# A change to a kernel

A Trainium2 kernel in Tile. Each change is traced through the code before it is run; then its result is given, and at the end why.

## The inputs

From the reference program:

~~~python
D_MODEL = 1024
BATCH = 1
SEQ = 256
DEPTH = 1
MLA_HEADS = 8
MLA_NOPE = 64
MLA_ROPE = 32
MLA_QK = MLA_NOPE + MLA_ROPE
MLA_V = 64
MLA_W = MLA_HEADS * MLA_V
MLA_Q_RANK = 256
MLA_KV_RANK = 128
ROPE_THETA = 10000.0
Q_BLOCK = 128
RWKV_HEADS = 8
RWKV_N = 64
RWKV_W = RWKV_HEADS * RWKV_N
DECAY_LORA = 64
AAA_LORA = 64
GATE_LORA = 128
MIX_W = MLA_W + RWKV_W
MLA_IN = MLA_Q_RANK + MLA_KV_RANK + MLA_ROPE
RWKV_IN = 3 * RWKV_W + DECAY_LORA + AAA_LORA + GATE_LORA
IN_W = MLA_IN + RWKV_IN
N_GROUPS = 4
EXPERTS_PER_GROUP = 8
N_EXPERTS = N_GROUPS * EXPERTS_PER_GROUP
TOP_K = 2
D_EXPERT = 256
NORM_EPS = 1e-6
LNX_EPS = 64e-5
DEPTH_2 = 2
D_PLE = 256
D_POOL = 512
D_CONV = D_MODEL - D_POOL
POOL_WINDOWS = (2, 4, 8, 16)
N_POOL_GROUPS = len(POOL_WINDOWS)
POOL_GROUP_DIM = D_POOL // N_POOL_GROUPS
CONV_WIDTH = 31
D_IN_PROJ = D_POOL + 2 * D_CONV
D_FF_DENSE = 2816
N_EXPERTS_2 = 8
D_FF_EXPERT = 3584
N_DENSE = (DEPTH_2 + 1) // 2
N_MOE = DEPTH_2 // 2
LN_EPS = 1e-5
def setup_inputs(seed=0):
    out = dict(first_inputs(seed))
    for name, value in second_inputs(seed + 1).items():
        if name != "x":
            out[name + "_2"] = value
    return out
def setup_inputs(seed=0):
    import zlib
    import numpy as np
    out = dict(_drawn_inputs(seed))
    spreads = {}
    factors = {'g_cq': 39.512,
     'rw_k_k': 44.671,
     'rw_k_a': 3.895,
     'rw_lnx_g': 7.944,
     'rw_lnx_b': 34.814,
     'b_group': 39.959,
     'b_expert': 22.173,
     'pool_scale_2': 5.848,
     'conv_b_2': 6.229,
     'conv_ln_g_2': 21.887,
     'conv_ln_b_2': 24.998,
     'g_kn': 16.512,
     'g_ckv': 3.293,
     'g_qn': 3.153,
     'g_mla_out': 6.902,
     'g_ffn': 4.526}
    for name, (base, spread) in spreads.items():
        noise = np.random.default_rng([zlib.crc32(name.encode()), seed]).standard_normal(out[name].shape)
        drawn = base * np.exp(spread * noise) if base else spread * noise
        out[name] = __import__('jax').numpy.asarray(drawn.astype(out[name].dtype))
    for name, factor in factors.items():
        out[name] = (out[name] * factor).astype(out[name].dtype)
    return out
~~~

## The kernel

This version passes the check below. Parts that the changes do not touch are left out, as marked.

~~~python
import math
from contextlib import ExitStack
import concourse.bass as bass
import concourse.tile as tile
from concourse import mybir
from concourse.masks import make_identity
F32 = mybir.dt.float32
F32R = mybir.dt.float32r
I32 = mybir.dt.int32
U32 = mybir.dt.uint32
AF = mybir.ActivationFunctionType
ALU = mybir.AluOpType
AX = mybir.AxisListType
PSUM = bass.MemoryType.PSUM
ADD, SUB, MUL = ALU.add, ALU.subtract, ALU.mult
MAX, MIN, EQ = ALU.max, ALU.min, ALU.is_equal
P = 128
D = 1024
KC = D // P
NT = 2
TOK = 256
# ... lines 22 to 27 left out
class Kern:
# ... lines 29 to 35 left out
    def psum(self, ctx, bufs=8, name="ps"):
        return ctx.enter_context(self.tc.tile_pool(name=name, bufs=bufs, space=PSUM))
    def ps(self, pool=None):
        return (pool or self.ps_pool).tile([P, 512], F32, tag="ps", name=self.nm("ps"))
# ... lines 40 to 49 left out
        self.one = self.c([P, 1])
        nc.vector.memset(self.one, 1.0)
        self.ident = self.c([P, P])
# ... lines 53 to 58 left out
    def stream_pools(self, ctx, raw=6, split=3, side="left"):
        tc = self.tc
        self.raw = ctx.enter_context(tc.tile_pool(name="raw", bufs=raw, reuse_waits="tile", side=side))
        self.spl = ctx.enter_context(tc.tile_pool(name="spl", bufs=split, reuse_waits="tile", side=side))
    def load(self, src, kc, n, room=None, queue=None, parts=1):
        r = self.t(self.raw, [P, kc, n], F32, tag="raw") if room is None else room.rearrange("p (k n) -> p k n", k=kc)
        for i in range(parts):
            o = (slice(None), slice(i * kc // parts, (i + 1) * kc // parts))
            self.loaded = (queue or self.nc.sync).dma_start(r[o], src.rearrange("(k p) n -> p k n", p=P)[o]).ins
        return r
    def split(self, src, shape=None, hi=None, lo=None, parts=1, engine=None):
        nc = self.nc
        if hi is None:
            shape = shape or list(src.shape)
            hi = self.t(self.spl, shape, F32R, tag="whi")
            lo = self.t(self.spl, shape, F32R, tag="wlo")
        parts = min(parts, src.shape[1]) if len(src.shape) > 2 else 1
        n = src.shape[1] // parts
        for i in range(parts):
            o = (slice(None), slice(i * n, (i + 1) * n))
            self.last = [nc.scalar.activation(hi[o], src[o], AF.Copy).ins,
                         (engine or nc.vector).tensor_tensor(lo[o], src[o], hi[o], op=SUB).ins]
        return hi, lo
    def behind(self, after):
        ctx = ExitStack()
        for i in after or ():
            ctx.enter_context(self.tc.issue_after(i))
        return ctx
    def mm3(self, out, a, b, first, last):
# ... lines 88 to 90 left out
        return mm(out, a[1], b[0], start=False, stop=last).ins
    def warm(self, func, after=None):
# ... lines 93 to 95 left out
    def columns(self, pool, items, tmp):
# ... lines 97 to 99 left out
        for name, ap in items:
            n = ap.shape[0]
            if rows + n > P:
                groups.append((group, rows))
                group, rows = [], 0
            group.append((name, ap, rows, n))
            rows += n
        groups.append((group, rows))
        for group, rows in groups:
            st = self.t(tmp, [P, P], F32, tag="colst", bufs=3)
# ... lines 110 to 112 left out
            nc.tensor.transpose(ps[:, :rows], st[:rows, :], self.ident[:rows, :rows])
# ... lines 114 to 118 left out
    def rstd(self, pool, ss, n, eps, shape=None):
# ... lines 120 to 123 left out
        self.root = nc.scalar.activation(v, v, AF.Sqrt).ins
        return v
    def transpose_rows(self, rows, hi, lo, col=None, bias=None, full=None):
        nc = self.nc
        for c in range(KC):
            ps = self.ps()
            for t in range(NT):
                nc.tensor.transpose(ps[:, t * P:(t + 1) * P], rows[t][:, c * P:(c + 1) * P], self.ident)
# ... lines 132 to 135 left out
            else:
                g = col[:, c:c + 1]
                nc.scalar.activation(hi[:, c, :], s, AF.Copy, scale=g)
                nc.vector.scalar_tensor_tensor(lo[:, c, :], s, g, hi[:, c, :], op0=MUL, op1=SUB)
def mixer1(K, a, x, late, beside):
    nc, tc = K.nc, K.tc
    with ExitStack() as ctx:
        def open_pool(name, bufs=1, side="left"):
# ... lines 144 to 147 left out
        tmp = open_pool("m1t", 2)[1]
# ... lines 149 to 152 left out
        K.ps_pool = K.psum(ctxA)
        T = lambda shape, dt=F32: K.t(pool, shape, dt)
        L = lambda shape, dt=F32: K.t(poolL, shape, dt)
        A = lambda shape, dt=F32: K.t(poolA, shape, dt)
        W = lambda shape, tag, dt=F32, bufs=None: K.t(tmp, shape, dt, tag=tag, bufs=bufs)
        WB = lambda shape, tag, dt=F32, bufs=None: K.t(tmpB, shape, dt, tag=tag, bufs=bufs)
        WC = lambda shape, tag, dt=F32, bufs=None: K.t(tmpC, shape, dt, tag=tag, bufs=bufs)
        WA = lambda shape, tag, dt=F32, bufs=None: K.t(tmpA, shape, dt, tag=tag, bufs=bufs)
        row = lambda ap: ap.rearrange("l (n p) -> (l n) p", p=P)
        cols = K.columns(pool, [("g_mix", row(a["g_mix"]))], tmp)
        K.warm(AF.Sqrt)
        w_in = lambda c0: K.load(a["w_in"][0, :, c0:c0 + 256], KC, 256)
        w_lat = lambda h: K.load(a["w_in"][0, h * 512:(h + 1) * 512, 0:416], 4, 416)
        early = [w_in(1952)]
        xr = []
        for t in range(NT):
# ... lines 169 to 171 left out
            rs = K.rstd(tmp, ss, D, 1e-6)
            xn = WA([P, D], "row")
            nc.vector.tensor_scalar(xn, x[:, t, :], rs, None, op0=MUL)
            xr.append(xn)
        hT = (A([P, KC, TOK], F32R), A([P, KC, TOK], F32R))
        K.transpose_rows(xr, hT[0], hT[1], col=cols["g_mix"])
# ... lines 178 to 183 left out
        ], tmp))
        omu = T([P, 14])
        nc.vector.tensor_scalar(omu, cols["mu"], -1.0, 1.0, op0=MUL, op1=ADD)
        oka = T([P, 4])
        nc.vector.tensor_scalar(oka, cols["k_a"], -1.0, 1.0, op0=MUL, op1=ADD)
        early += [w_lat(0), w_lat(1)]
        w2 = A([64, 512])
        nc.sync.dma_start(w2, a["rw_w2"][0])
        a2 = A([P, 512])
        nc.sync.dma_start(a2[64:128, :], a["rw_a2"][0])
        g2 = A([P, 512])
        nc.sync.dma_start(g2, a["rw_g2"][0])
        w0 = A([1, 512])
        nc.sync.dma_start(w0, a["rw_w0"])
        pos = T([P, NT], I32)
        nc.sync.dma_start(pos, a["positions"].rearrange("b (t p) -> p (b t)", p=P))
        g = nc.gpsimd
        cum = T([P, 260])
# ... lines 202 to 212 left out
        bo = T([P, P])
# ... lines 214 to 216 left out
        pick = T([P, P])
# ... lines 218 to 222 left out
        gmask = T([P, 128])
# ... lines 224 to 229 left out
        lmask = T([P, 7, P])
# ... lines 231 to 242 left out
        def feats(col0, width, each):
            for m in range(width // P):
                if m % 2 == 0:
                    w = K.split(early[0] if col0 == 1952 else w_in(col0 + m * P))
# ... lines 247 to 255 left out
        lora = A([P, 2, TOK])
# ... lines 257 to 259 left out
        halves = [K.split(early[1 + h]) for h in range(2)]
        gt, lat = L([P, 4, TOK]), L([P, NT, 416])
        lss = T([P, 2, NT])
# ... lines 263 to 272 left out
        sg = A([P, NT, 512])
        for t in range(NT):
# ... lines 275 to 277 left out
            nc.scalar.activation(sg[:, t, :], ps, AF.Sigmoid)
        ag = A([P, 4, TOK])
# ... lines 280 to 291 left out
        ei, ex, ev = A([P, 4, TOK]), A([P, 4, TOK]), A([P, 4, TOK])
        for c in range(4):
            ps = K.ps()
            for t in range(NT):
                l = sg[:, t, c * P:(c + 1) * P]
# ... lines 297 to 303 left out
        hsum = T([P, 32])
# ... lines 305 to 313 left out
        rr = A([P, 4, TOK])
# ... lines 315 to 318 left out
        kr, kk = A([P, 4, TOK]), A([P, 4, TOK])
# ... lines 320 to 324 left out
        def k_each(m, ps):
# ... lines 326 to 330 left out
            norms.append((m, sq))
# ... lines 332 to 346 left out
        rn = A([P, TOK])
# ... lines 348 to 378 left out
        K.ps_pool = K.psum(ctx, 4, "ps1")
# ... lines 380 to 414 left out
        for i, gcol in enumerate((cols["g_cq"][:, 0:1], cols["g_cq"][:, 1:2], cols["g_ckv"][:, 0:1])):
            ps = K.ps(ps_mla)
            for t in range(NT):
                nc.tensor.transpose(ps[:, t * P:(t + 1) * P], lat[:, t, i * P:(i + 1) * P], K.ident)
# ... lines 419 to 423 left out
        K.roots = []
        def heads(t):
            ts_ = slice(t * P, (t + 1) * P)
# ... lines 427 to 446 left out
            K.roots.append(K.root)
# ... lines 448 to 461 left out
            nc.vector.tensor_tensor(x1, q1, q2, op=SUB)
            nc.vector.tensor_tensor(x2, q3, q4, op=ADD)
            qT = WC([96, 8, P], "qT", bufs=1)
            for i, dst in enumerate((qT, kT[:, :, ts_])):
                for h in range(0, 8, 4):
                    ps = K.ps(ps_mla)
                    for hh in range(4):
                        nc.tensor.transpose(ps[:96, hh * P:(hh + 1) * P], qh[:, i, h + hh, :], K.ident)
                    nc.scalar.activation(dst[:, h:h + 4, :], ps[:96, :].rearrange("p (h t) -> p h t", h=4), AF.Copy)
            return qT
        def attend(t, qT):
# ... lines 473 to 476 left out
            for h4 in range(0, 8, 4):
# ... lines 478 to 493 left out
                for i in range(0, len(blocks), 4):
                    ps = K.ps(ps_mla)
                    for k, (h, b) in enumerate(blocks[i:i + 4]):
                        nc.tensor.transpose(ps[:, k * P:(k + 1) * P], s[:, h, b * P:(b + 1) * P], K.ident)
# ... lines 498 to 510 left out
            rs = K.rstd(tmp, ss, 512, 1e-6)
# ... lines 512 to 516 left out
        hf = lambda j: slice(64 * j, 64 * j + 64)
        HG, GR = [], []
        for t in range(NT):
            HG.append(K.t(poolB, [P, 8, P]))
            GR.append([K.t(poolB, [P, 8, 64]) for _ in range(2)])
# ... lines 522 to 535 left out
        id4 = K.ident.unsqueeze(1).to_broadcast([P, 4, P])
# ... lines 537 to 555 left out
        for t in range(NT):
            for j in range(2):
                ps = K.ps()
                for m in range(4):
                    nc.tensor.transpose(ps[:, m * P:(m + 1) * P], BK[:, m, t, 2 * j:2 * j + 2, :].rearrange("p j s -> p (j s)"),
                                        K.ident)
                o = K.t(poolB, [P, 512])
                nc.scalar.activation(o, ps, AF.Copy)
                BKr.append(o)
        for lev in range(1, 6):
            hl = {u: level(u, lev) for u in units}
            zs = {}
            for u in units:
                z = each4(hl[u], lambda h: xx[u][:, h, :])
                zs[u] = WB([P, 4, P], "TZ", bufs=4)
                with K.behind(K.roots[:1] if lev == 1 and u == units[0] else None):
# ... lines 572 to 583 left out
        for t in range(NT):
            ps = K.ps()
            for m in range(4):
                for j in range(2):
                    nc.tensor.matmul(ps[hf(1 - j), m * P:(m + 1) * P], X[:, m, t, 4 + j, :], K.ident, start=True, stop=True)
# ... lines 589 to 593 left out
            for m in range(4):
                nc.tensor.transpose(ps[:, m * P:(m + 1) * P], X[:, m, t, 2:4, :].rearrange("p j s -> p (j s)"), K.ident)
# ... lines 596 to 608 left out
        S = None
# ... lines 610 to 649 left out
            if c < 3:
                S = S2
                if c < 2:
                    Sg = WB([P, 4, 64], "Sg")
                    for m in range(4):
                        nc.scalar.activation(Sg[:, m, :], S[:, m, :], AF.Copy, scale=gam[:, m, c + 1:c + 2])
        bonus()
        ctxB.close()
        late_pool = lambda name, bufs: late.enter_context(tc.tile_pool(name=name, bufs=bufs, reuse_waits="tile", side="right"))
        poolD, tmpD = late_pool("m1D", 1), late_pool("m1Dt", 2)
# ... lines 660 to 665 stand in the diff
            bc = lambda z: z.unsqueeze(2).to_broadcast([P, 8, 64])
            m1 = WD([P, 8], "m1")
            nc.vector.tensor_reduce(m1, y, axis=AX.X, op=ADD)
            nc.vector.tensor_scalar(m1, m1, 1.0 / 64, None, op0=MUL)
            yc = WD([P, 8, 64], "TX")
            nc.vector.tensor_tensor(yc, y, bc(m1), op=SUB)
            sq = WD([P, 8, 64], "TY")
            nc.scalar.activation(sq, yc, AF.Square)
            m2 = WD([P, 8], "m2")
            nc.vector.tensor_reduce(m2, sq, axis=AX.X, op=ADD)
            rs = K.rstd(tmpD, m2, 64, 64e-5)
            nc.vector.tensor_tensor(yc, yc, bc(rs), op=MUL)
            yn.append(yc.rearrange("p h v -> p (h v)"))
        for m in range(4):
            ps = K.ps()
            for t in range(NT):
                nc.tensor.transpose(ps[:, t * P:(t + 1) * P], yn[t][:, m * P:(m + 1) * P], K.ident)
            o = WD([P, TOK], "fin")
            nc.scalar.activation(o, ps[:, :TOK], AF.Identity, scale=cols["lnx_g"][:, m:m + 1],
                                 bias=cols["lnx_b"][:, m:m + 1])
# ... lines 686 to 695 stand in the diff
            ps = K.ps(ps_mla)
            for t in range(NT):
                nc.tensor.transpose(ps[:, t * P:(t + 1) * P], out[:, t, m * P:(m + 1) * P], K.ident)
            gcol = cols["g_mla_out"][:, m:m + 1]
            nc.scalar.activation(cat[0][:, m, :], ps[:, :TOK], AF.Copy, scale=gcol)
            nc.vector.scalar_tensor_tensor(cat[1][:, m, :], ps[:, :TOK], gcol, cat[0][:, m, :], op0=MUL, op1=SUB)
    def finish():
        for nh in range(2):
            ps = [K.ps() for _ in range(NT)]
            for h in range(2):
                w = ahead[h] if nh == 0 else w_o(nh, h)
# ... lines 707 to 711 left out
            for t in range(NT):
                o = x[:, t, nh * 512:(nh + 1) * 512]
                nc.vector.tensor_tensor(o, ps[t], o, op=ADD)
    return finish
def iota_row(K, pool, n, base=0, dt=F32):
    nc = K.nc
    it = K.t(pool, [P, n], I32, tag=f"ioti{n}", bufs=1)
    nc.gpsimd.iota(it, pattern=[[1, n]], base=base, channel_multiplier=0)
# ... lines 720 to 722 left out
def top2(K, pool, vals, iota, A):
    nc = K.nc
    n = vals.shape[-1]
    W = lambda shape, tag, dt=F32: K.t(pool, shape, dt, tag=tag, bufs=2)
    m8, i8, f8, o1 = W([P, 8], "m8"), W([P, 8], "i8", U32), W([P, 8], "f8"), W([P, n], "o1")
    nc.vector.max(m8, vals)
    nc.vector.max_index(i8, m8, vals)
    nc.vector.tensor_copy(f8, i8)
    nc.vector.tensor_scalar(o1, iota[:, :n], f8[:, 0:1], None, op0=EQ)
    return m8, f8, nc.vector.scalar_tensor_tensor(A, iota[:, :n], f8[:, 1:2], o1, op0=EQ, op1=ADD).ins
def top2_weights(K, pool, m8, f8, iota, comb, scale=None):
    nc = K.nc
    n = comb.shape[-1]
    W = lambda shape, tag, dt=F32: K.t(pool, shape, dt, tag=tag, bufs=2)
    d, w1, w2, c1 = W([P, 1], "d"), W([P, 1], "w1"), W([P, 1], "w2"), W([P, n], "c1")
    nc.vector.tensor_tensor(d, m8[:, 1:2], m8[:, 0:1], op=SUB)
# ... lines 739 to 744 left out
    nc.vector.tensor_scalar(c1, iota[:, :n], f8[:, 0:1], w1, op0=EQ, op1=MUL)
    nc.vector.tensor_scalar(comb, iota[:, :n], f8[:, 1:2], w2, op0=EQ, op1=MUL)
    nc.vector.tensor_tensor(comb, comb, c1, op=ADD)
def moe1_small(K, a, pool):
    nc = K.nc
    T = lambda shape: K.t(pool, shape)
    E = 32
    wr = T([P, KC, 36])
    nc.scalar.dma_start(wr[:, :, 0:4], a["w_group"][0].rearrange("(p k) n -> p k n", k=KC))
    nc.scalar.dma_start(wr[:, :, 4:36], a["w_expert"][0].rearrange("(p k) n -> p k n", k=KC))
    br = T([P, 36])
    nc.scalar.dma_start(br[:, 0:4], a["b_group"].to_broadcast([P, 4]))
    nc.scalar.dma_start(br[:, 4:36], a["b_expert"].to_broadcast([P, E]))
    gp = T([P, KC])
    nc.scalar.dma_start(gp, a["g_ffn"].rearrange("l (p k) -> p (l k)", k=KC))
    return wr, br, gp
def moe1(K, a, x, wpool, small, beside=None, cap=32):
    nc, tc = K.nc, K.tc
    E, F = 32, 256
    with ExitStack() as ctx:
        def open_pool(name, bufs=1):
            return ctx.enter_context(tc.tile_pool(name=name, bufs=bufs, reuse_waits="tile", side="right"))
        pool, tmp, more = open_pool("e1"), open_pool("e1t", 2), open_pool("e1w", 2)
        T = lambda shape, dt=F32: K.t(pool, shape, dt)
        W = lambda shape, tag, dt=F32, bufs=None: K.t(tmp, shape, dt, tag=tag, bufs=bufs)
        wr, br, gp = small
        iota = iota_row(K, pool, 32)
        slots = iota
        if cap < 32:
            slots = T([P, 32])
            nc.gpsimd.tensor_copy(slots, iota)
            nc.gpsimd.memset(slots[:, cap:], -7.0)
        xn = (T([P, NT, D], F32R), T([P, NT, D], F32R))
        xp = K.t(more, [P, NT, D], tag="half", bufs=1)
        sq = T([P, NT, 2])
# ... lines 780 to 783 left out
        rs = T([P, NT])
        for t in range(NT):
            ss = W([P, 1], "ss")
            nc.vector.tensor_tensor(ss, sq[:, t, 0:1], sq[:, t, 1:2], op=ADD)
            nc.vector.tensor_copy(rs[:, t:t + 1], K.rstd(tmp, ss, D, 1e-6))
        tT = W([P, KC, TOK], "xg", bufs=1)
        for k in range(KC):
            ps = K.ps()
            for t in range(NT):
                nc.tensor.transpose(ps[:, t * P:(t + 1) * P], x[:, t, :].rearrange("q (p k) -> q k p", k=KC)[:, k, :], K.ident)
            if k % 2:
                nc.scalar.activation(tT[:, k, :], ps[:, :TOK], AF.Copy, scale=gp[:, k:k + 1])
            else:
# ... lines 797 to 811 stand in the diff
        for t in range(NT):
            for o, i in ((0, 0), (8, 4)):
                n = 4 if i == 0 else E
                nc.vector.scalar_tensor_tensor(lt[:, t, o:o + n], lg[:, t * 36 + i:t * 36 + i + n], rs[:, t:t + 1], br[:, i:i + n],
                                               op0=MUL, op1=ADD)
        tops = []
        for t in range(NT):
            g8, gi, gf = W([P, 8], "g8"), W([P, 8], "gi", U32), W([P, 8], "gf")
            nc.vector.max(g8, lt[:, t, 0:8])
            nc.vector.max_index(gi, g8, lt[:, t, 0:8])
            nc.vector.tensor_copy(gf, gi)
            oh, ob = W([P, 4], "oh"), W([P, 4], "ob")
            nc.vector.tensor_scalar(oh, iota[:, 0:4], gf[:, 0:1], None, op0=EQ)
            nc.vector.tensor_scalar(ob, oh, -NEG, NEG, op0=MUL, op1=ADD)
            em = W([P, 4, 8], "em")
# ... lines 827 to 838 stand in the diff
        nc.vector.scalar_tensor_tensor(slot, ps[:, :2 * E].rearrange("p (t e) -> p t e", t=2), 1.0, A.bitcast(F32), op0=ADD, op1=MUL)
        nc.vector.tensor_scalar(slot, slot, -1.0, None, op0=ADD)
        def hots(e0):
            h = W([P, NT, 8, 32], "hot", F32R)
            for t in range(NT):
                eq = nc.vector.tensor_tensor(h[:, t], slots.unsqueeze(1).to_broadcast([P, 8, 32]),
                                             slot[:, t, e0:e0 + 8].unsqueeze(2).to_broadcast([P, 8, 32]), op=EQ).ins
            return h.rearrange("p t e s -> p t (e s)"), eq
        hotr, eq = hots(0)
        with K.behind([eq]):
            for t in range(NT):
                m8, f8, g8, gf = tops[t]
                nm, ex, gs = W([P, 1], "nm"), W([P, 4], "ex"), W([P, 1], "gs")
                nc.vector.tensor_scalar(nm, g8[:, 0:1], -1.0, None, op0=MUL)
                nc.scalar.activation(ex, lt[:, t, 0:4], AF.Exp, bias=nm, accum_out=gs)
                nc.vector.reciprocal(gs, gs)
                top2_weights(K, tmp, m8, f8, iota, comb[:, t, :], gs)
        for t in range(NT):
            nc.vector.scalar_tensor_tensor(over[:, t, :], slot[:, t, :], float(cap), comb[:, t, :], op0=ALU.is_ge, op1=MUL)
        ps = K.ps()
        for t in range(NT):
            nc.tensor.matmul(ps[:, :E], K.ones_r, A[:, t, :], start=(t == 0), stop=(t == 1))
        most, mosti = T([P, 1]), T([P, 1], I32)
        with K.behind([eq]):
            nc.vector.tensor_reduce(most, ps[:, :E], axis=AX.X, op=MAX)
        nc.vector.tensor_copy(mosti, most)
        def past():
            n = nc.values_load(mosti[0:1, 0:1], min_val=0, max_val=TOK)
            with tc.If(n > cap):
                tT = K.t(more, [P, 2, KC, F], F32, tag="gu")[:, 0]
                for k in range(KC):
                    ps = K.ps(K.ps_f)
                    for t in range(NT):
                        for i in range(2):
                            nc.tensor.matmul(ps[:, t * P:(t + 1) * P], xn[i].bitcast(F32)[:, t, k * P:(k + 1) * P], K.ident,
                                             start=(i == 0), stop=(i == 1))
                    nc.vector.tensor_scalar(tT[:, k, :], ps[:, :TOK], gp[:, k:k + 1], None, op0=MUL)
                w = K.t(more, [P, 2, KC, F], F32, tag="gu")
                v = K.t(more, [P, 2, D], tag="half", bufs=1)
                with tc.For_i(0, E, 1) as e:
# ... lines 879 to 882 left out
                    for t in range(NT):
                        ps = K.ps(K.ps_f)
                        for k in range(KC):
                            nc.tensor.matmul(ps, tT[:, k, t * P:(t + 1) * P], w[:, :, k, :], start=(k == 0), stop=(k == KC - 1))
                        sg, hid = W([P, F], "sg", bufs=1), W([P, F], "hid", bufs=1)
                        nc.scalar.activation(sg, ps[:, :F], AF.Silu)
                        nc.vector.tensor_tensor(hid.rearrange("q (k p) -> q p k", k=2), sg.rearrange("q (p k) -> q p k", k=2),
                                                ps[:, F:].rearrange("q (p k) -> q p k", k=2), op=MUL)
                        pt = K.ps(K.ps_f)
                        for k in range(2):
                            nc.tensor.transpose(pt[:, k * P:(k + 1) * P], hid[:, k * P:(k + 1) * P], K.ident)
# ... lines 894 to 906 left out
        for g in range(8):
            o = (g % 2) * P
            if g % 2 == 0:
# ... lines 910 to 913 left out
                for k in range(KC):
                    ps = K.ps()
                    n = 0
                    for z in xn:
# ... lines 918 to 920 left out
                            n += 1
                    if k % 2:
                        nc.scalar.activation(xg[:, k, :], ps[:, :256], AF.Copy, scale=gp[:, k:k + 1])
                    else:
                        nc.vector.tensor_scalar(xg[:, k, :], ps[:, :256], gp[:, k:k + 1], None, op0=MUL)
            for e in range(len(gu), min(4 * g + 4 + AHEAD[g], E)):
                w = K.t(more if e % 7 > 4 else wpool, [P, 2, KC, F], F32, tag="gu")
                parts = [w[:, 0], w[:, 1]]
                if e % 8 == 7 and e < 31:
                    parts[0] = K.t(more, [P, KC, F], F32, tag="half", bufs=1)
# ... lines 931 to 936 stand in the diff
                nc.sync.dma_start(w, a["w_down"][0, e].rearrange("(p k) d -> p k d", k=2))
                wd.append(w)
            if g == 7:
                past()
            ps = K.ps()
            for k in range(KC):
                for e in range(4):
                    for z, i in wg[e]:
                        to = ps[32 * e:32 * e + 32, i:i + F] if len(wg[e]) > 1 else ps[32 * e:32 * e + 32, :]
                        nc.tensor.matmul(to, xg[:, k, o + 32 * e:o + 32 * e + 32], z[:, k] if len(wg[e]) > 1 else z[:, :, k, :],
                                         start=(k == 0 and i == 0), stop=(k == KC - 1 and i == wg[e][-1][1]))
            sg = W([P, F], "sg", bufs=1)
            nc.scalar.activation(sg, ps[:, :F], AF.Silu)
            hid = W([P, F], "hid", bufs=1)
            nc.vector.tensor_tensor(hid.rearrange("q (k p) -> q p k", k=2), sg.rearrange("q (p k) -> q p k", k=2),
                                    ps[:, F:].rearrange("q (p k) -> q p k", k=2), op=MUL)
            pt = K.ps()
            for k in range(2):
                nc.tensor.transpose(pt[:, k * P:(k + 1) * P], hid[:, k * P:(k + 1) * P], K.ident)
# ... lines 956 to 958 left out
            for t in range(NT):
                nc.tensor.transpose(pt[:, t * P:(t + 1) * P], hotf[:, t, o:o + P], K.ident)
# ... lines 961 to 966 left out
            for e in range(4):
                r = slice(32 * e, 32 * e + 32)
                nc.vector.tensor_copy(cw[r], ps[r, e:e + 1])
            for h in range(2):
                dh = (W([P, 512], "dhi", F32R, 1), W([P, 512], "dlo", F32R, 1))
                ps = K.ps()
                hs = slice(h * 512, (h + 1) * 512)
# ... lines 974 to 978 left out
                nc.vector.scalar_tensor_tensor(dh[1], ps, cw, dh[0], op0=MUL, op1=SUB)
# ... lines 980 to 989 left out
PARTS = 4
# ... lines 991 to 996 left out
class Block2:
    def __init__(self, K, a, x):
        self.K, self.a, self.x = K, a, x
    def room(self, pool, xg_bufs):
        self.pool, self.xg_bufs = pool, xg_bufs
        self.pw = self.T([P, NT, D])
    def phase(self, name, f, *args):
        with self.K.tc.tile_pool(name=name, bufs=2, reuse_waits="tile") as self.tmp:
            f(*args)
    def T(self, shape, dt=F32):
        return self.K.t(self.pool, shape, dt)
    def W(self, shape, tag, dt=F32, bufs=None):
        return self.K.t(self.tmp, shape, dt, tag=tag, bufs=bufs)
    def pair(self, shape=(P, KC, TOK)):
        return tuple(self.K.t(self.pool, list(shape), F32R, tag=tag) for tag in ("xTh", "xTl"))
    def params(self, pool, brief, tmp):
        K, a = self.K, self.a
        row = lambda ap: ap.rearrange("l (n p) -> (l n) p", p=P)
        self.cols = K.columns(pool, [
            ("scale", row(a["pool_scale_2"])), ("cb", row(a["conv_b_2"])), ("lg", row(a["conv_ln_g_2"])),
            ("lb", row(a["conv_ln_b_2"]))] + [
            (f"w{l}", a["conv_w_2"][l, :, 0:P]) for l in range(2)], tmp)
        self.cw = K.columns(brief, [(f"w{l}", a["conv_w_2"][l].rearrange("j (c p) -> (j c) p", p=P)) for l in range(2)], tmp)
        self.taps = [K.t(pool, [P, NV, 8, 4]) for l in range(2)]
        self.id32 = K.t(pool, [P, 32])
    def fill_taps(self):
        K, nc = self.K, self.K.nc
        for l in range(2):
# ... lines 1025 to 1027 left out
            for g in range(4):
                i = slice(32 * g, 32 * g + 32)
                ps = K.ps()
                for r in range(4):
                    for m in range(NV):
                        n = 8 if r < 3 else 7
                        nc.tensor.matmul(ps[32 * r:32 * r + 32, 8 * m:8 * m + n], K.ident[i, i], w[i, CV + m, r:31:4],
# ... lines 1035 to 1038 left out
        for r in range(4):
            i = slice(32 * r, 32 * r + 32)
            nc.vector.tensor_copy(self.id32[i, :], K.ident[i, i])
    def pads(self):
        K, nc = self.K, self.K.nc
        self.rc = self.W([P, 4, TOK], "rc", bufs=1)
        cnt = iota_row(K, self.tmp, 16, base=1)
# ... lines 1046 to 1051 left out
    def rows_T(self, hl, tiles=range(NT)):
        K, nc = self.K, self.K.nc
        for t in tiles:
            for q in range(2):
                ps = K.ps()
                for c in range(4):
                    cc = 4 * q + c
                    nc.tensor.transpose(ps[:, c * P:(c + 1) * P], self.x[:, t, cc * P:(cc + 1) * P], K.ident)
                o = lambda z: z[:, 4 * q:4 * q + 4, t * P:(t + 1) * P]
                K.split(ps.rearrange("p (c t) -> p c t", c=4), hi=o(hl[0]), lo=o(hl[1]))
    def feat(self, hl, wh, m, ps):
        K = self.K
# ... lines 1064 to 1070 left out
    def quarter(self, src, q, h):
        return self.K.split(self.K.load(src[q * 512:(q + 1) * 512, h * 512:(h + 1) * 512], 4, 512), parts=PARTS)
    def rows_out(self, hl, src, acc, halves=(0, 1), ahead={}, hook=None, at=0, cols=(0, 1)):
        K = self.K
        after, ws = None, {}
        for q in halves:
            for n, (t, h) in enumerate(((0, 0), (0, 1), (1, 0), (1, 1)) if q or at else ((0, 0), (1, 0), (0, 1), (1, 1))):
                if h not in cols:
                    continue
                if (q, h) not in ws:
                    with K.behind(after):
                        ws[q, h] = ahead[q, h] if (q, h) in ahead else self.quarter(src, q, h)
                parts = len(acc[t]) - 1 if h else 1
                for p in range(parts):
                    i = slice(p * 512 // parts, (p + 1) * 512 // parts)
# ... lines 1086 to 1092 left out
    def norm(self, acc, gname, bname, l, tags=("lng", "lnb"), sizes=(D, D), bufs=1, after=None, gb=None):
        K, nc, a, x = self.K, self.K.nc, self.a, self.x
        gb = gb or [self.W([P, n], tag, bufs=bufs)[:, :D] for tag, n in zip(tags, sizes)]
        with K.behind(after):
            for z, n in zip(gb, (gname, bname)):
                (nc.sync if after else nc.scalar).dma_start(z, a[n][l:l + 1, :].to_broadcast([P, D]))
        for t in range(NT):
# ... lines 1100 to 1108 left out
            rs = K.rstd(self.tmp, mv[:, 1:2], 1, 1e-5)
            for h in range(2):
                i = slice(h * 512, (h + 1) * 512)
                nc.vector.scalar_tensor_tensor(x[:, t, i], x[:, t, i], mv[:, 0:1], gb[0][:, i], op0=SUB, op1=MUL)
                K.applied = [nc.vector.scalar_tensor_tensor(x[:, t, i], x[:, t, i], rs, gb[1][:, i], op0=MUL, op1=ADD).ins]
        yield NT
    def mixer(self, l):
        K, nc, a, x = self.K, self.K.nc, self.a, self.x
        col = lambda n, m: self.cols[n][:, 4 * l + m:4 * l + m + 1]
        win = a["w_in_2"][l]
        if l:
            wr = self.T([P, KC, 8])
            nc.sync.dma_start(wr, a["router_w_2"][0].rearrange("(k p) n -> p k n", p=P))
            self.wr = K.split(wr, hi=self.T([P, KC, 8], F32R), lo=self.T([P, KC, 8], F32R))
        blk = lambda c0, qs=(0, 1): [K.split(K.load(win[q * 512:(q + 1) * 512, c0:c0 + 512], 4, 512), parts=PARTS) for q in qs]
# ... lines 1124 to 1126 left out
        with K.behind(K.last):
# ... lines 1128 to 1130 left out
        with K.behind(first):
# ... lines 1132 to 1136 left out
        for m in range(4):
# ... lines 1138 to 1149 left out
            nc.gpsimd.tensor_tensor(d, d, u[:, 16:], op=SUB)
            ds.append(d)
# ... lines 1152 to 1157 left out
        with K.behind(first):
# ... lines 1159 to 1162 left out
        for m in ORD:
# ... lines 1164 to 1166 left out
            sg = self.W([P, TOK], "sgate", bufs=1)
            nc.scalar.activation(sg, pg[:, :TOK], AF.Sigmoid)
            vp = self.W([P, TOK + 30], "vpad", bufs=2) if m else self.W([P, TOK + 30], "vpad0", bufs=1)
            nc.gpsimd.memset(vp[:, 0:30], 0.0)
            nc.vector.tensor_tensor(vp[:, 30:], sg, pv[:, :TOK], op=MUL)
            if m == 0:
                v0 = vp
            if m >= CV:
# ... lines 1175 to 1185 left out
                v4.append(v)
# ... lines 1187 to 1190 left out
        for m in range(4):
# ... lines 1192 to 1194 left out
            nc.vector.scalar_tensor_tensor(cat[1][:, m, :], ps[:, :TOK], col("scale", m), cat[0][:, m, :], op0=MUL, op1=SUB)
        for m in range(NV):
# ... lines 1197 to 1203 left out
            if m == 0:
                dg.append(diagonals(3))
        ps = K.ps()
# ... lines 1207 to 1215 left out
        ps = K.ps()
        for m in range(4):
            nc.tensor.matmul(ps[:, :TOK], K.ones, sq[:, m, :], start=(m == 0), stop=(m == 3))
        rs = K.rstd(self.tmp, ps[:, :TOK], 512, 1e-5)
# ... lines 1220 to 1222 left out
        for m in range(4):
            nc.vector.tensor_tensor(y[:, m, :], y[:, m, :], rs, op=MUL)
            nc.scalar.activation(y[:, m, :], y[:, m, :], AF.Silu, scale=col("lg", m), bias=col("lb", m))
            K.split(y[:, m, :], hi=sp[0][:, m, :], lo=sp[1][:, m, :])
# ... lines 1227 to 1229 left out
        w = [K.split(K.load(a["conv_pw_2"][l], 4, 512), parts=PARTS)]
        cat = [self.W([P, 4 * TOK], tag, F32R, 1).rearrange("p (c t) -> p c t", c=4) for tag in ("cbth", "cbtl")]
        for m in range(4):
            ps = K.ps()
            self.feat(sp, w, m, ps[:, :TOK])
            K.split(ps[:, :TOK], hi=cat[0][:, m, :], lo=cat[1][:, m, :])
# ... lines 1236 to 1246 left out
    def ple_part(self, l):
        K = self.K
        w = K.load(self.a["ple_w_2"][l], 2, D)
        if l:
            self.ple_w = K.split(w, parts=PARTS, engine=K.nc.gpsimd)
# ... lines 1252 to 1254 left out
        for c in range(2):
            K.split(w[:, c, :], hi=hi[c], lo=lo[c])
        self.ple_w = (hi, lo)
    def ple_rows(self, l):
        K, nc, a = self.K, self.K.nc, self.a
# ... lines 1260 to 1264 left out
        for t in range(NT):
            ps = K.ps()
            for c in range(2):
                nc.tensor.transpose(ps[:, c * P:(c + 1) * P], pr[t][:, c * P:(c + 1) * P], K.ident)
            K.split(ps[:, :256].rearrange("p (c t) -> p c t", c=2), hi=pT[0][:, :, t * P:(t + 1) * P], lo=pT[1][:, :, t * P:(t + 1) * P])
        return pT
    def ple_products(self, t, pT):
        K, nc = self.K, self.K.nc
        of = lambda z, c, i: z[c][:, i] if isinstance(z, list) else z[:, c, i]
        for h in range(2):
            i = slice(h * 512, (h + 1) * 512)
# ... lines 1276 to 1279 left out
    def ple(self, l, out=None):
        K, nc, a, x = self.K, self.K.nc, self.a, self.x
        gate = a["ple_gate_w_2"][l]
        if l:
            xT = self.xT
            ahead = {(0, h): K.split(K.load(gate[0:512, h * 512:(h + 1) * 512], 4, 512), parts=PARTS, engine=nc.gpsimd) for h in range(2)}
            acc = [[K.ps() for _ in range(2 + t)] for t in range(NT)]
            self.rows_out(xT, gate, acc, ahead=ahead, hook=lambda: self.rows_T(xT, (1,)), at=1)
# ... lines 1288 to 1292 left out
        for t, c0, n in ((0, 0, 512), (0, 512, 512), (1, 0, 512)) + (((1, 512, 256), (1, 768, 256)) if l else ((1, 512, 512),)):
            g = self.W([P, 512], "pg")[:, :n]
            h, i = c0 // 512 + c0 // 256 % 2, slice(c0, c0 + n)
# ... lines 1296 to 1300 left out
    def dense(self):
        K, nc, a = self.K, self.K.nc, self.a
        xT, after = self.xT, self.after
# ... lines 1304 to 1306 left out
        for f in range(nf + 1):
            u, m = divmod(f, 2)
            if f < nf:
                if m == 0:
                    c0 = u * 256
                    w1 = [K.split(K.load(a["dense_w1_2"][0, :, c0:c0 + 256], KC, 256))]
                    w3 = [K.split(K.load(a["dense_w3_2"][0, :, c0:c0 + 256], KC, 256))]
# ... lines 1314 to 1316 left out
                sg, hd = self.W([P, TOK], "fsg"), self.W([P, TOK], "fhd")
                nc.scalar.activation(sg, ps[:, :TOK], AF.Silu)
                if f == nf - 1:
                    K.warm(AF.Sqrt, sg[:, 0:1])
                nc.vector.tensor_tensor(hd, sg, ps[:, TOK:], op=MUL)
                hh = K.split(hd, hi=self.W([P, TOK], "fhh", F32R), lo=self.W([P, TOK], "fhl", F32R))
            if todo is not None:
                f_, hh_ = todo
                if f_ % 2 == 0:
                    with K.behind(after if f_ == 0 else None):
                        w2 = K.split(K.load(a["dense_w2_2"][0, f_ * P:f_ * P + 256, :], 2, D))
# ... lines 1328 to 1334 left out
    def moe(self, cap=P):
        K, nc, tc, a, x = self.K, self.K.nc, self.K.tc, self.a, self.x
        E, NS, HALF = 8, 2, P // 2
        MS, R = 1792, 7
        BANKS = ((0, 512), (512, 512), (1024, 512), (1536, 256))
        iota = iota_row(K, self.pool, P)
# ... lines 1341 to 1346 left out
        ps = K.ps()
        for t in range(NT):
            n = 0
            for z in self.wr:
# ... lines 1351 to 1356 left out
        for t in range(NT):
            rows = [nc.scalar.activation(xs[0][:, t, :], x[:, t, :], AF.Copy).ins]
            nc.vector.tensor_tensor(xs[1][:, t, :], x[:, t, :], xs[0][:, t, :], op=SUB)
        lT = self.W([P, 512], "sg", bufs=1)[:E, :TOK]
        nc.vector.tensor_copy(lT, ps[:E, :TOK])
        lg = K.ps()
        for t in range(NT):
            nc.tensor.transpose(lg[:, t * E:(t + 1) * E], lT[:, t * P:(t + 1) * P], K.ident[:E, :E])
        lt = self.W([P, NT, E], "lt")
        nc.vector.tensor_copy(lt, lg[:, :NT * E].rearrange("p (t e) -> p t e", t=2))
        A, comb, slot = self.T([P, NT, E], F32R), self.T([P, NT, E]), self.T([P, NT, E])
        tops = [top2(K, self.tmp, lt[:, t, :], iota, A[:, t, :]) for t in range(NT)]
        ps = K.ps()
        nc.tensor.matmul(ps[:, :2 * E], K.upper_r, A.rearrange("p t e -> p (t e)"), start=True, stop=False)
        nc.tensor.matmul(ps[:, E:2 * E], K.ones_r, A[:, 0, :], start=False, stop=True)
        for t in range(NT):
            nc.tensor.matmul(ps[:, 2 * E:3 * E], K.ones_r, A[:, t, :], start=(t == 0), stop=(t == 1))
        nc.vector.scalar_tensor_tensor(slot, ps[:, :2 * E].rearrange("p (t e) -> p t e", t=2), 1.0, A.bitcast(F32), op0=ADD, op1=MUL)
        nc.vector.tensor_scalar(slot, slot, -1.0, None, op0=ADD)
        cnt, cnti = self.T([P, E]), self.T([P, E], I32)
        nc.scalar.activation(cnt, ps[:, 2 * E:3 * E], AF.Copy)
        slots = K.t(self.pool, [P, P], F32, tag=f"ioti{P}", bufs=1)
        nc.gpsimd.tensor_copy(slots.rearrange("p (s i) -> p i s", i=2), iota.rearrange("p (i s) -> p i s", i=2))
        twice = iota[:, :HALF].unsqueeze(1).to_broadcast([P, 2, HALF])
        def gather(e):
            h = self.W([P, NT, P], "hot", F32R)
            for t in range(NT):
                self.hot = [nc.vector.tensor_scalar(h[:, t, :], slots, slot[:, t, e:e + 1], None, op0=EQ).ins]
# ... lines 1385 to 1419 left out
        def up(few, e, g, to, k, w):
            for b, (o, n) in enumerate(BANKS):
                piece(few, g[:, k], w, slice(o, o + n), to[b][:, :n], k == 0, k == KC - 1, b < 2)
        def down(few, s, hd, acc, j, w):
            c0, c, cuts = j % 4 * MS, j % 4 * MS, 0
            while c < c0 + MS:
                c1 = min((c // 512 + 1) * 512, c0 + MS)
                r, h = divmod(c // 512, 2)
                i, to = slice(c - c0, c1 - c0), acc[h][:, c % 512:c % 512 + c1 - c]
# ... lines 1429 to 1432 left out
                else:
                    o = slice(h * HALF, h * HALF + HALF) if few else slice(0, P)
                    mm(to[o], hd[1][:, R + r, ::2 if few else 1], w[0][:, i], start=False, stop=False)
                c = c1
        def turn(few, rows, pt, c0):
            for c in range(c0, min(c0 + 4, 2 * R)):
                z = rows[:, c // R * (MS // 2) + c % R:(c // R + 1) * (MS // 2):R]
                o = pt[:, (c - c0) * P:(c - c0 + 1) * P]
                nc.tensor.transpose(o.rearrange("p (s i) -> p i s", i=2) if few else o, z, K.ident)
        def transposed(e, h):
            ps = K.ps()
            two = self.W([P, 512], "sg", bufs=1)[:, :TOK].rearrange("p (t q) -> p t q", t=NT)
            for t in range(NT):
                nc.vector.tensor_scalar(two[:, t, :].rearrange("p (i s) -> p i s", i=2), twice, slot[:, t, e:e + 1], None, op0=EQ)
            arms(e, lambda few: [nc.tensor.transpose(ps[:, t * P:(t + 1) * P], two[:, t, :] if few else
                                                     h[:, t, :].bitcast(F32), K.ident) for t in range(NT)])
# ... lines 1449 to 1458 left out
        def ended(acc, h, bufs=1):
            return K.split(acc[h], hi=self.W([P, 512], "dh", F32R, 1), lo=self.W([P, 512], "dl", F32R, 1))
# ... lines 1461 to 1468 left out
        def finish_last(e, acc, hotT):
            z = self.W([P, MS], "gs", F32R, 1)
            ds = [ended(acc, 0), K.split(acc[1], hi=z[:, :512], lo=z[:, 512:1024])]
# ... lines 1472 to 1475 left out
            for t in self.norm(None, "ln2_g_2", "ln2_b_2", 1, after=[K.loaded], gb=[gb[:, :D], gb[:, D:2 * D]]):
                if t == 1:
                    self.rows_T(self.xT, (0,))
                if t < NT:
                    with K.behind(K.applied if t else None):
                        for h in range(2):
                            add(e, ps[t][h], t, h)
        def past():
            ps = K.ps()
            n = nc.values_load(mosti[0:1, 0:1], min_val=0, max_val=TOK)
            with tc.If(n > cap):
# ... lines 1487 to 1490 left out
                sg = b0[:, 1536:]
                w = b1[:, :1024]
                hd, hT = b1[:, 1024:1536], self.W([P, 512], "sg", bufs=1)
# ... lines 1494 to 1501 left out
                for r0 in range(cap, TOK, P):
# ... lines 1503 to 1505 left out
                    with tc.For_i(0, E, 1) as e:
# ... lines 1507 to 1509 left out
                        with tc.If(ne_ > r0):
                            for t in range(NT):
                                nc.vector.tensor_scalar(h2[:, t, :], iota, sl[:, t, 0:1], None, op0=EQ)
# ... lines 1513 to 1520 left out
                            for t in range(NT):
                                nc.tensor.transpose(ps[:, t * P:(t + 1) * P], h2[:, t, :], K.ident)
                            nc.vector.tensor_copy(hotT, ps[:, :TOK].rearrange("p (t q) -> p t q", t=2))
                            pick = lambda n_: a[n_][0, bass.ds(e, 1)].rearrange("e k f -> (e k) f")
                            for s in range(7):
                                i = slice(s * 512, (s + 1) * 512)
                                half(pick("exp_w1_2")[:, i])
                                nc.scalar.activation(sg, ps, AF.Silu)
# ... lines 1529 to 1567 left out
        def ahead(n):
# ... lines 1569 to 1593 left out
        def turned(i, c, pts):
# ... lines 1595 to 1603 left out
            sg = self.W([P, 512], "sg", bufs=1)
# ... lines 1605 to 1667 left out
def whole(tc, a, out):
    nc = tc.nc
    with ExitStack() as ctx:
        K = Kern(nc, tc, ctx)
# ... lines 1672 to 1679 left out
        with ExitStack() as late:
            small = []
            def beside(tmp):
                B.params(b2c, m1c, tmp)
                small.extend(moe1_small(K, a, m1c))
# ... lines 1685 to 1693 left out
        K.ps_pool = K.psum(ctx, name="ps4")
# ... lines 1695 to 1732 left out
~~~

## The check

Each version is built for the chip and then run in the instruction-level simulator with its race detector on. The run must end, and the outputs must be finite and agree with the reference within bounds. A version can fail by a data race, a semaphore race, a deadlock, NaN or inf, wrong values, a read of memory that it has not written, or a refusal by the build. The simulator fills memory that was never written with NaN and refuses most reads of bytes that still belong to an earlier tile. Tile gives a tile its slot at its first write; tiles of one tag take their slots in the order in which the code first writes them, while other ready work may be reordered; a deadlock over slots is found when the kernel is built.

## Change 1, to the kernel above

~~~diff
--- before.py
+++ after.py
@@ -660,6 +660,10 @@
         K.stream_pools(late, 3, 2, "right")
         WD = lambda shape, tag, dt=F32, bufs=None: K.t(tmpD, shape, dt, tag=tag, bufs=bufs)
         cat = (K.t(poolD, [P, KC, TOK], F32R), K.t(poolD, [P, KC, TOK], F32R))
+        w_o = lambda nh, h, engine=None: K.split(
+            K.load(a["w_o"][0, h * 512:(h + 1) * 512, nh * 512:(nh + 1) * 512], 4, 512, queue=nc.gpsimd if nh and h else None),
+            engine=engine)
+        ahead = [w_o(0, h) for h in range(2)]
         yn = []
         for t in range(NT):
             y = yrow[t]
@@ -686,10 +690,6 @@
             nc.vector.tensor_tensor(o, o, bon[:, m, :], op=ADD)
             nc.vector.tensor_tensor(o, o, gt[:, m, :], op=MUL)
             K.split(o, hi=cat[0][:, 4 + m, :], lo=cat[1][:, 4 + m, :])
-        w_o = lambda nh, h, engine=None: K.split(
-            K.load(a["w_o"][0, h * 512:(h + 1) * 512, nh * 512:(nh + 1) * 512], 4, 512, queue=nc.gpsimd if nh and h else None),
-            engine=engine)
-        ahead = [w_o(0, h) for h in range(2)]
         attend(1, qT1)
         beside(tmp)
         for m in range(4):
@@ -797,15 +797,14 @@
                 nc.vector.tensor_scalar(tT[:, k, :], ps[:, :TOK], gp[:, k:k + 1], None, op0=MUL)
         ps = K.ps()
         for k in range(KC):
-            nc.tensor.matmul(ps[:36, :TOK], wr[:, k, :], tT[:, k, :], start=(k == 0), stop=(k == KC - 1))
-        lT = W([P, TOK], "sg", bufs=1)[:36, :]
-        nc.vector.tensor_copy(lT, ps[:36, :TOK])
+            nc.tensor.matmul(ps[64 * (k % 2):64 * (k % 2) + 36, :TOK], wr[:, k, :], tT[:, k, :], start=(k < 2), stop=(k >= KC - 2))
+        lT = W([P, TOK], "sg", bufs=1)
+        nc.vector.tensor_copy(lT[:36], ps[:36, :TOK])
+        nc.scalar.activation(lT[64:100], ps[64:100, :TOK], AF.Copy)
         lg = K.ps()
         for t in range(NT):
-            turn = nc.tensor.transpose(lg[:, t * 36:(t + 1) * 36], lT[:, t * P:(t + 1) * P], K.ident[:36, :36]).ins
-        if beside:
-            with K.behind([turn]):
-                beside()
+            for r in (slice(0, 36), slice(64, 100)):
+                nc.tensor.matmul(lg[:, t * 36:(t + 1) * 36], lT[r, t * P:(t + 1) * P], K.ident[r, r], start=(r.start == 0), stop=(r.start == 64))
         lt = T([P, NT, 40])
         nc.gpsimd.memset(lt, NEG)
         A, comb, slot, over = T([P, NT, E], F32R), T([P, NT, E]), T([P, NT, E]), T([P, NT, E])
@@ -827,12 +826,14 @@
             nc.vector.tensor_tensor(em, lt[:, t, 8:40].rearrange("p (g e) -> p g e", g=4),
                                     oh.unsqueeze(2).to_broadcast([P, 4, 8]), op=MUL)
             nc.vector.tensor_tensor(em, em, ob.unsqueeze(2).to_broadcast([P, 4, 8]), op=ADD)
-            tops.append(top2(K, tmp, em.rearrange("p g e -> p (g e)"), iota, A[:, t, :])[:2] + (g8, gf))
+            *top, chosen = top2(K, tmp, em.rearrange("p g e -> p (g e)"), iota, A[:, t, :])
+            tops.append((*top, g8, gf))
         for t in range(NT):
             nc.scalar.activation(xp[:, t, :].rearrange("q (k p) -> q p k", k=KC),
                                  x[:, t, :].rearrange("q (p k) -> q p k", k=KC), AF.Copy, scale=rs[:, t:t + 1])
             nc.scalar.activation(xn[0][:, t, :], xp[:, t, :], AF.Copy)
-            nc.gpsimd.tensor_tensor(xn[1][:, t, :], xp[:, t, :], xn[0][:, t, :], op=SUB)
+            with K.behind([chosen]):
+                nc.vector.tensor_tensor(xn[1][:, t, :], xp[:, t, :], xn[0][:, t, :], op=SUB)
         ps = K.ps()
         nc.tensor.matmul(ps[:, :2 * E], K.upper_r, A.rearrange("p t e -> p (t e)"), start=True, stop=False)
         nc.tensor.matmul(ps[:, E:2 * E], K.ones_r, A[:, 0, :], start=False, stop=True)
@@ -931,6 +932,8 @@
                 for z, n in zip(parts, ("w_gate", "w_up")):
                     nc.sync.dma_start(z, a[n][0, e].rearrange("(p k) f -> p k f", k=KC))
                 gu.append([(w, 0)] if e % 8 < 7 or e == 31 else [(z, i * F) for i, z in enumerate(parts)])
+            if g == 1 and beside:
+                beside()
             wg, wd = gu[4 * g:], []
             for e in range(4 * g, 4 * g + 4):
                 w = K.t(wpool, [P, 2, D], F32, tag=("dn1", "dn0")[e % 4 // 2], bufs=2)
~~~

### Trace

1. The hunks in order.
- Hunks 1 and 2: `w_o` and `ahead = [w_o(0, h) for h in range(2)]` move above the `yn` loop; tags `raw`, `whi`, `wlo` of the pools from `K.stream_pools(late, 3, 2, "right")`.
- Hunk 3: the router matmuls go to two groups in one `ps` tile, partitions 0:36 and 64:100; `lT` grows from 36 to 128 partitions with tag `sg`; a VectorE copy and a ScalarE copy read `ps`; the transposes into `lg` become four accumulating matmuls; the `beside()` call leaves.
- Hunk 4: `top2`'s third return value is kept as `chosen`; the `xn[1]` subtraction moves from GpSimd to VectorE, behind `chosen`.
- Hunk 5: `beside()` is called in the expert loop at `g == 1`.

2. Hunks 1 and 2, slots. Each `w_o` takes one `raw` tile [128, 4, 512] and one `whi` and one `wlo`. Two calls need 2 of 3 `raw` slots and 2 of 2 slots of `whi` and of `wlo`, as before. Does anything between the new and old place take those tags? `K.split(o, hi=cat[0][:, 4 + m, :], lo=cat[1][:, 4 + m, :])` passes `hi` and `lo`, so `if hi is None` is skipped and nothing is allocated. `WD` draws from `tmpD`. The pools exist already, since `K.stream_pools` stands above the new lines. The splits are read in `finish` at `nh == 0`, so the earlier write still precedes them.

3. Hunk 3, router groups. k = 0: output `ps[0:36, :256]`, start true. k = 1: `ps[64:100, :256]`, start true. k = 4: 0:36, neither flag. k = 6: 0:36, stop. k = 7: 64:100, stop. Does the start of k = 1 clear the bits of k = 0? The Trainium skill, page "PSUM — Partial Sum Buffer", states that a first matmul clears the whole bank on ⌈M/32⌉·32 partitions from the output's first partition. With M = 36 that is partitions 0–63 for k = 0 and 64–127 for k = 1. The quadrants are disjoint, so both groups accumulate intact. The operands `wr[:, k, :]` and `tT[:, k, :]` span all 128 partitions from 0, so all eight share one row tile and differ only in column tile (0 and 64), which may share a bank. Even chunks sum in 0:36, odd chunks in 64:100.

4. The two copies. `nc.vector.tensor_copy(lT[:36], ps[:36, :TOK])` and `nc.scalar.activation(lT[64:100], ps[64:100, :TOK], AF.Copy)` read one bank from two engines. Tile serialises any two engines on one bank of a tensor, and the quadrants differ as well. Input and output start on the same partition in each. Both read only partitions that step 3 wrote. `lT` occupies the same bytes per partition as before, 256 × 4 = 1024.

5. The matmuls into `lg`, by hand. `lg` is one tile [128, 512] fp32, one bank.
- t = 0, r = 0:36: `lg[:, 0:36]`, stationary `lT[0:36, 0:128]`, moving `K.ident[0:36, 0:36]`, start true.
- t = 0, r = 64:100: `lg[:, 0:36]`, stationary `lT[64:100, 0:128]`, moving `K.ident[64:100, 64:100]`, stop true.
- t = 1, r = 0:36: `lg[:, 36:72]`, start true.
- t = 1, r = 64:100: `lg[:, 36:72]`, stop true.
Reads: rows 36:64 and 100:128 of `lT` are never written and never read. `K.ident[64:100, 64:100]` is a 36 × 36 identity whose start partition matches the stationary operand's.

6. Values if the four ran one after another. The second adds the odd-chunk sum to the even-chunk sum, which gives the full logits transposed. The start at t = 1 clears bits over the bank, not data, and the t = 0 group is closed by then, so columns 0:36 keep their sum. The arithmetic is right under serial execution.

7. Is serial execution given? The Trainium skill, page "TensorE: Matmul & The Clock Gate", states that the row tile follows from the operands' start partition and that matmuls in distinct row groups run concurrently, a few nanoseconds apart in start. Here r = 0:36 sits in rows 0–63 and r = 64:100 in rows 64–127: two row tiles, issued back to back. Both write `lg[:, t * 36:(t + 1) * 36]` on all 128 partitions, the same bank, the same four quadrants, the same 36 columns. The Trainium skill, page "PSUM — Partial Sum Buffer", states that different row tiles cannot access one bank at the same time, that software must synchronise them, and that such writes raised the collision error at four or more fp32 columns. These are 36 columns wide.

8. Does any line order the pair? Tile gives two TensorE instructions queue order only, which does not separate row tiles; safety needs a PSUM tile for each row tile. The loop uses the single `lg = K.ps()` for both values of `r`. Matmuls start and finish in program order, yet their writes overlap in time. The second matmul's wait on the ScalarE copy is a wait on another engine, not on the first matmul's completion. No instruction stands between them, and the t = 1, r = 0:36 matmul follows the t = 0, r = 64:100 one with every input ready. The removed `nc.tensor.transpose` calls all read partitions 0:36, one row tile, so the conflict is new. Finding: unordered TensorE writes from two row tiles into one bank.

9. Hunk 4. `top2` returns three values; `*top, chosen` gives `m8, f8` and the instruction, and `tops[t]` still unpacks to `m8, f8, g8, gf`. `chosen` is the t = 1 VectorE instruction, traced before the subtraction. It depends on `lt` and `iota`, not on `xn`, so the added edge forms no cycle. The subtraction has the form of `(engine or nc.vector).tensor_tensor(lo[o], src[o], hi[o], op=SUB)`: SBUF operands, both inputs at partition 0, legal for VectorE. `xp` and `xn[0]` are written by the two activations just above it.

10. Hunk 5. The `beside` passed to `moe1` is named in lines left out, so its pools and tags cannot be traced. The removed block carried only an issue-order edge to `turn`; data dependencies remain Tile's. The call runs once, at `g == 1`, outside `tc.If` and `tc.For_i`, which `past()` enters at `g == 7`.

11. Weighing. Steps 2 to 6 and 9 close on printed lines; step 10 stays open. Steps 7 and 8 give a fault in the structure of the code: nothing on any schedule separates the two row tiles writing `lg`. It is met at the router, ahead of the moved `beside()` at run time. A refusal by the build, of this pair or of slots around `beside()`, would come earlier, but no printed line shows one. The forecast is a PSUM bank conflict on `lg`, reported as a data race.

Verdict before the run: it fails with a data race (chance of passing: 22 in 100).

### Result

The version failed with a data race.

~~~text
PsumBankConflict: PSUM bank conflict (core 0): PE WRITE(ps_482_2385) and the earlier PE WRITE(ps_482_2385) both use PSUM bank 4, partitions 0-31, and nothing orders them: the earlier instruction is PE instruction #1080 and engine PE is only synchronized with PE instructions through #1079. PSUM collision: two Tensor Engine matmuls from different row tiles (stationary operands at SBUF partitions 0 and 64, tiling mode 64x128) write the same PSUM bank quadrant (partitions 0-127 and 0-127) without ordering. The PE array runs different row tiles of one tiling mode concurrently; on trn2 this is NRT error 1004 (PSUM_COLLISION) at 4 or more fp32 columns per matmul and silently wrong sums at 1-2 columns.
Prior Instruction I-2386 :  PE Matmult wait:S[DVE_49]>=304 out=[dt.float32@ps_482_2385_set:[[512, 128], [1, 36]]] in=[dt.float32@t_3_63_set:[[128, 36], [1, 36]], dt.float32@sg_481_2382_set:[[256, 36], [1, 128]]] start_tensor_calc=True stop_tensor_calc=False tile_size=(64, 128) tile_position=(0, 0) 
Current Instruction I-2387 :  PE Matmult wait:S[Activation_49]>=212 out=[dt.float32@ps_482_2385_set:[[512, 128], [1, 36]]] in=[dt.float32@t_3_63_set+8256:[[128, 36], [1, 36]], dt.float32@sg_481_2382_set+16384:[[256, 36], [1, 128]]] start_tensor_calc=False stop_tensor_calc=True tile_size=(64, 128) tile_position=(64, 0) 
~~~

## Trying a fix

Steps 7 and 8 found it: `ps_482_2385` is `lg`; I-2386 and I-2387 are the t = 0 pair at `tile_position` (0, 0) and (64, 0), #1080 the unawaited first. A repair must give each row tile its own PSUM tile and add the halves after evacuation.

~~~diff
--- before.py
+++ after.py
@@ -802,8 +802,8 @@
         nc.vector.tensor_copy(lT[:36], ps[:36, :TOK])
         nc.scalar.activation(lT[64:100], ps[64:100, :TOK], AF.Copy)
-        lg = K.ps()
-        for t in range(NT):
-            for r in (slice(0, 36), slice(64, 100)):
-                nc.tensor.matmul(lg[:, t * 36:(t + 1) * 36], lT[r, t * P:(t + 1) * P], K.ident[r, r], start=(r.start == 0), stop=(r.start == 64))
+        lgs = [K.ps() for _ in range(2)]
+        for t in range(NT):
+            for lg, r in zip(lgs, (slice(0, 36), slice(64, 100))):
+                nc.tensor.matmul(lg[:, t * 36:(t + 1) * 36], lT[r, t * P:(t + 1) * P], K.ident[r, r], start=True, stop=True)
         lt = T([P, NT, 40])
         nc.gpsimd.memset(lt, NEG)
@@ -812,6 +812,7 @@
             for o, i in ((0, 0), (8, 4)):
                 n = 4 if i == 0 else E
-                nc.vector.scalar_tensor_tensor(lt[:, t, o:o + n], lg[:, t * 36 + i:t * 36 + i + n], rs[:, t:t + 1], br[:, i:i + n],
-                                               op0=MUL, op1=ADD)
+                for lg, z in zip(lgs, (br[:, i:i + n], lt[:, t, o:o + n])):
+                    nc.vector.scalar_tensor_tensor(lt[:, t, o:o + n], lg[:, t * 36 + i:t * 36 + i + n], rs[:, t:t + 1], z,
+                                                   op0=MUL, op1=ADD)
         tops = []
         for t in range(NT):
~~~

Each bank of `lgs` now takes writes from one row tile only, and slot reuse waits for VectorE's reads. Each VectorE instruction takes one PSUM tensor: even half times `rs` plus `br`, then odd half times `rs` plus that. One more `ps` slot is live, and rounding shifts slightly, which could flip a near tie. The unseen `beside()` at `g == 1` passed the build but ran no further; that is the main remaining risk. Chance of passing: 80 in 100.

The patched version passed the check.

The run confirms a cure in the simulator; the patched version was not run on a chip. "A repair must give each row tile its own PSUM tile" is too strong: making the second matmul wait for the first's completion, or contracting rows 0:100 in one row tile, with the two identities stacked in the moving operand and rows 36:64 of both operands set to zero, would also serve. The patch gives up the sum in PSUM: one more `ps` slot is live and four VectorE instructions into `lt` become eight. No run tested the moved `beside()` alone.

## Why change 1 failed

The deciding rule is in the message and in the PSUM page cited in step 7: different row tiles must not access one bank at once, and software must order them. That page reports error 1004 from four fp32 columns up, so a chip is exposed whenever the two overlap (not run). Before the change, the transposes read `lT` on partitions 0:36 alone, one row tile, so queue order was enough.

The trace in hindsight. Steps 7 and 8 decided it: the message shows the second matmul waiting only on ScalarE. The clause in step 8 that safety needs a PSUM tile for each row tile is too strong, since a wait for the first matmul's completion would also serve. Step 8 also named the pair of t = 0, r = 64:100 and t = 1, r = 0:36; the run stopped earlier, so that pair was not reported, and the patched version puts its two matmuls in different tiles. Step 10 rested on left-out lines: the build accepted the moved `beside()`, and the patched version keeps it. That version also keeps the hunks of steps 2, 3, 4 and 9, which passed together, in the simulator only.

To carry over. When two TensorE instructions use different row tiles of one tiling mode, as with operands that start at SBUF partitions 0 and 64, check whether they write the same PSUM bank and quadrants, and if so whether anything makes the second wait for the first to complete. TensorE queue order does not separate row tiles of one tiling mode, even inside one accumulation group.
